# Feed-forward: hand-over from the seven-product input stage to the output projection (early output weights, staggered hidden loads, later residual fetch)

A Trainium2 kernel in Tile, reviewed for correctness before it was run.

## The reference

~~~python
import math
import jax
import jax.numpy as jnp
from jax import lax
import numpy as np
D_MODEL = 1024
BATCH = 1
SEQ = 1024
DEPTH = 2
GRID_W = 64
CTX_LEN = 256
N_EVEN = (DEPTH + 1) // 2
N_ODD = DEPTH // 2
D_CONV = D_MODEL // 2
CONV_WIDTH = 31
D_SSM = D_MODEL // 2
SSM_GROUP = 16
N_SSM_GROUPS = D_SSM // SSM_GROUP
SSM_STATE = 64
DT_MIN = 1e-3
DT_MAX = 1e-1
D_IN_AB = 2 * D_CONV + D_SSM
HEAD_DIM = 128
N_HEADS = D_MODEL // HEAD_DIM
N_KV_HEADS = N_HEADS // 4
AXIS_ROPE_DIM = HEAD_DIM // 2
ROPE_THETA = 10000.0
Q_BLOCK = 128
D_Q = N_HEADS * HEAD_DIM
D_KV = N_KV_HEADS * HEAD_DIM
D_IN_C = D_Q + 2 * D_KV
D_FF = int(math.ceil(8 * D_MODEL / 3 / 256)) * 256
ALPHA = (2 * DEPTH) ** 0.25
OUT_SCALE = (8 * DEPTH) ** -0.25
LN_EPS = 1e-5
RMS_EPS = 1e-6
kernel_name = "hybrid_conv_s5_gqa_dit_block"
def layer_norm(x, g, b):
    x32 = x.astype(jnp.float32)
    mu = jnp.mean(x32, axis=-1, keepdims=True)
    var = jnp.mean(jnp.square(x32 - mu), axis=-1, keepdims=True)
    return ((x32 - mu) * lax.rsqrt(var + LN_EPS)).astype(x.dtype) * g + b
def rms_norm(x, g):
    x32 = x.astype(jnp.float32)
    y = x32 * lax.rsqrt(jnp.mean(jnp.square(x32), axis=-1, keepdims=True) + RMS_EPS)
    return y.astype(x.dtype) * g
def modulate(x, shift, scale):
    return x * (1 + scale) + shift
def swiglu(h, w_in, w_out):
    gate, up = jnp.split(h @ w_in, 2, axis=-1)
    return (jax.nn.silu(gate) * up) @ w_out
def conformer_conv(a_in, conv_w, conv_b, ln_g, ln_b):
    val, gate = jnp.split(a_in, 2, axis=-1)
    a = val * jax.nn.sigmoid(gate)
    pad = CONV_WIDTH // 2
    a = lax.conv_general_dilated(a, conv_w[:, None, :], window_strides=(1,), padding=[(pad, pad)],
                                 dimension_numbers=("NWC", "WIO", "NWC"),
                                 feature_group_count=D_CONV) + conv_b
    return jax.nn.silu(layer_norm(a, ln_g, ln_b))
def _ssm_combine(e1, e2):
    a1, b1 = e1
    a2, b2 = e2
    return a1 * a2, a2 * b1 + b2
def ssm_discretize(lam_re, lam_im, log_dt, b_re, b_im, c_re, c_im):
    lam = lax.complex(lam_re.astype(jnp.float32), lam_im.astype(jnp.float32))
    dt = jnp.exp(log_dt.astype(jnp.float32))[..., None]
    lam_bar = jnp.exp(lam * dt)
    b_mat = lax.complex(b_re.astype(jnp.float32), b_im.astype(jnp.float32))
    b_bar = ((lam_bar - 1.0) / lam)[..., None] * b_mat
    c_mat = lax.complex(c_re.astype(jnp.float32), c_im.astype(jnp.float32))
    return lam_bar, b_bar, c_mat
def ssm_scan(u, lam_bar, b_bar, s0, reverse):
    b, n, _ = u.shape
    ug = u.astype(jnp.float32).reshape(b, n, N_SSM_GROUPS, SSM_GROUP).astype(jnp.complex64)
    bu = jnp.einsum("blgh,gph->blgp", ug, b_bar)
    first = n - 1 if reverse else 0
    bu = bu.at[:, first].add(lam_bar * s0)
    a = jnp.broadcast_to(lam_bar, bu.shape)
    _, s = lax.associative_scan(_ssm_combine, (a, bu), reverse=reverse, axis=1)
    return s
def ssm_readout(u, s_fwd, s_bwd, c_mat, d_skip, w_glu, b_glu):
    b, n, _ = u.shape
    y = jnp.einsum("blgp,ghp->blgh", s_fwd, c_mat[0]) + jnp.einsum("blgp,ghp->blgh", s_bwd, c_mat[1])
    y = jnp.real(y).reshape(b, n, D_SSM) + d_skip.astype(jnp.float32) * u.astype(jnp.float32)
    y = jax.nn.gelu(y.astype(u.dtype))
    return y * jax.nn.sigmoid(y @ w_glu + b_glu)
def conv_ssm_mixer(h_lat, h_ctx, need_ctx, w_in, conv_w, conv_b, conv_ln_g, conv_ln_b,
                   lam_re, lam_im, log_dt, b_re, b_im, c_re, c_im, d_skip, w_glu, b_glu, w_out):
    lam_bar, b_bar, c_mat = ssm_discretize(lam_re, lam_im, log_dt, b_re, b_im, c_re, c_im)
    p_lat = h_lat @ w_in
    p_ctx = h_ctx @ w_in
    u_lat = p_lat[..., 2 * D_CONV:]
    u_ctx = p_ctx[..., 2 * D_CONV:]
    zero = jnp.zeros((h_ctx.shape[0], N_SSM_GROUPS, SSM_STATE), jnp.complex64)
    s_ctx_f = ssm_scan(u_ctx, lam_bar[0], b_bar[0], zero, False)
    s_ctx_b = ssm_scan(u_ctx, lam_bar[1], b_bar[1], zero, True)
    s_lat_f = ssm_scan(u_lat, lam_bar[0], b_bar[0], s_ctx_f[:, -1], False)
    s_lat_b = ssm_scan(u_lat, lam_bar[1], b_bar[1], s_ctx_b[:, 0], True)
    y_lat = jnp.concatenate(
        [conformer_conv(p_lat[..., :2 * D_CONV], conv_w, conv_b, conv_ln_g, conv_ln_b),
         ssm_readout(u_lat, s_lat_f, s_lat_b, c_mat, d_skip, w_glu, b_glu)], axis=-1) @ w_out
    y_ctx = None
    if need_ctx:
        y_ctx = jnp.concatenate(
            [conformer_conv(p_ctx[..., :2 * D_CONV], conv_w, conv_b, conv_ln_g, conv_ln_b),
             ssm_readout(u_ctx, s_ctx_f, s_ctx_b, c_mat, d_skip, w_glu, b_glu)], axis=-1) @ w_out
    return y_lat, y_ctx
def axial_rope_tables(n_tokens):
    rows = n_tokens // GRID_W
    row_idx, col_idx = jnp.meshgrid(jnp.arange(rows, dtype=jnp.float32),
                                    jnp.arange(GRID_W, dtype=jnp.float32), indexing="ij")
    freqs = ROPE_THETA ** (-jnp.arange(0, AXIS_ROPE_DIM, 2, dtype=jnp.float32) / AXIS_ROPE_DIM)
    ang = jnp.concatenate([row_idx.reshape(-1, 1) * freqs, col_idx.reshape(-1, 1) * freqs], axis=-1)
    return jnp.cos(ang), jnp.sin(ang)
def apply_rope(x, cos, sin):
    x32 = x.astype(jnp.float32)
    x1, x2 = jnp.split(x32, 2, axis=-1)
    c = cos[None, :, None, :]
    s = sin[None, :, None, :]
    return jnp.concatenate([x1 * c - x2 * s, x1 * s + x2 * c], axis=-1).astype(x.dtype)
def block_attention(q, k, v):
    b, lq, _, hd = q.shape
    grp = N_HEADS // N_KV_HEADS
    n_blk = lq // Q_BLOCK
    qb = q.reshape(b, n_blk, Q_BLOCK, N_KV_HEADS, grp, hd).transpose(1, 0, 2, 3, 4, 5)
    scale = hd ** -0.5
    def one_block(q_blk):
        s = jnp.einsum("bqkgd,bskd->bkgqs", q_blk, k).astype(jnp.float32) * scale
        p = jax.nn.softmax(s, axis=-1).astype(v.dtype)
        return jnp.einsum("bkgqs,bskd->bqkgd", p, v)
    o = lax.map(one_block, qb)
    return o.transpose(1, 0, 2, 3, 4, 5).reshape(b, lq, N_HEADS * hd)
def attention_mixer(h_lat, h_ctx, need_ctx, cos, sin, w_in, q_norm_g, k_norm_g, w_out):
    b, n, _ = h_lat.shape
    m = h_ctx.shape[1]
    q, k, v = jnp.split(h_lat @ w_in, [D_Q, D_Q + D_KV], axis=-1)
    q = apply_rope(rms_norm(q.reshape(b, n, N_HEADS, HEAD_DIM), q_norm_g), cos, sin)
    k = apply_rope(rms_norm(k.reshape(b, n, N_KV_HEADS, HEAD_DIM), k_norm_g), cos, sin)
    v = v.reshape(b, n, N_KV_HEADS, HEAD_DIM)
    k_ctx, v_ctx = jnp.split(h_ctx @ w_in[:, D_Q:], 2, axis=-1)
    k_ctx = rms_norm(k_ctx.reshape(b, m, N_KV_HEADS, HEAD_DIM), k_norm_g)
    v_ctx = v_ctx.reshape(b, m, N_KV_HEADS, HEAD_DIM)
    o_lat = block_attention(q, jnp.concatenate([k, k_ctx], axis=1), jnp.concatenate([v, v_ctx], axis=1))
    y_lat = o_lat @ w_out
    y_ctx = None
    if need_ctx:
        q_ctx = rms_norm((h_ctx @ w_in[:, :D_Q]).reshape(b, m, N_HEADS, HEAD_DIM), q_norm_g)
        y_ctx = block_attention(q_ctx, k_ctx, v_ctx) @ w_out
    return y_lat, y_ctx
def setup_inputs(seed: int = 0) -> dict:
    key = jax.random.key(seed)
    ks = jax.random.split(key, 32)
    f32 = jnp.float32
    def nrm(k, shape, scale=1.0):
        return scale * jax.random.normal(k, shape, f32)
    gs = (N_EVEN, 2, N_SSM_GROUPS, SSM_STATE)
    n_idx = jnp.arange(SSM_STATE, dtype=f32)
    return {
        "x": nrm(ks[0], (BATCH, SEQ, D_MODEL)),
        "c": nrm(ks[1], (BATCH, D_MODEL)),
        "ctx": nrm(ks[2], (BATCH, CTX_LEN, D_MODEL)),
        "c_ctx": nrm(ks[3], (D_MODEL,)),
        "w_mod": nrm(ks[4], (DEPTH, D_MODEL, 6 * D_MODEL), D_MODEL ** -0.5),
        "b_mod": nrm(ks[5], (DEPTH, 6 * D_MODEL), 0.02),
        "ln_g": 1.0 + nrm(ks[6], (DEPTH, 2, D_MODEL), 0.05),
        "ln_b": nrm(ks[7], (DEPTH, 2, D_MODEL), 0.02),
        "w_in_ab": nrm(ks[8], (N_EVEN, D_MODEL, D_IN_AB), D_MODEL ** -0.5),
        "conv_w": nrm(ks[9], (N_EVEN, CONV_WIDTH, D_CONV), CONV_WIDTH ** -0.5),
        "conv_b": nrm(ks[10], (N_EVEN, D_CONV), 0.02),
        "conv_ln_g": 1.0 + nrm(ks[11], (N_EVEN, D_CONV), 0.05),
        "conv_ln_b": nrm(ks[12], (N_EVEN, D_CONV), 0.02),
        "ssm_lambda_re": -0.5 + nrm(ks[13], gs, 0.02),
        "ssm_lambda_im": jnp.pi * n_idx + nrm(ks[14], gs, 0.02),
        "ssm_log_dt": jax.random.uniform(ks[15], (N_EVEN, 2, N_SSM_GROUPS), f32,
                                         math.log(DT_MIN), math.log(DT_MAX)),
        "ssm_b_re": nrm(ks[16], (N_EVEN, 2, N_SSM_GROUPS, SSM_STATE, SSM_GROUP), (2 * SSM_GROUP) ** -0.5),
        "ssm_b_im": nrm(ks[17], (N_EVEN, 2, N_SSM_GROUPS, SSM_STATE, SSM_GROUP), (2 * SSM_GROUP) ** -0.5),
        "ssm_c_re": nrm(ks[18], (N_EVEN, 2, N_SSM_GROUPS, SSM_GROUP, SSM_STATE), (2 * SSM_STATE) ** -0.5),
        "ssm_c_im": nrm(ks[19], (N_EVEN, 2, N_SSM_GROUPS, SSM_GROUP, SSM_STATE), (2 * SSM_STATE) ** -0.5),
        "ssm_d": nrm(ks[20], (N_EVEN, D_SSM)),
        "ssm_w_glu": nrm(ks[21], (N_EVEN, D_SSM, D_SSM), D_SSM ** -0.5),
        "ssm_b_glu": nrm(ks[22], (N_EVEN, D_SSM), 0.02),
        "w_out_ab": nrm(ks[23], (N_EVEN, D_CONV + D_SSM, D_MODEL), (D_CONV + D_SSM) ** -0.5 * OUT_SCALE),
        "w_in_c": nrm(ks[24], (N_ODD, D_MODEL, D_IN_C), D_MODEL ** -0.5),
        "q_norm_g": 1.0 + nrm(ks[25], (N_ODD, HEAD_DIM), 0.05),
        "k_norm_g": 1.0 + nrm(ks[26], (N_ODD, HEAD_DIM), 0.05),
        "w_out_c": nrm(ks[27], (N_ODD, D_Q, D_MODEL), D_Q ** -0.5 * OUT_SCALE),
        "w_ffn_in": nrm(ks[28], (DEPTH, D_MODEL, 2 * D_FF), D_MODEL ** -0.5),
        "w_ffn_out": nrm(ks[29], (DEPTH, D_FF, D_MODEL), D_FF ** -0.5 * OUT_SCALE),
    }
def reference(x, c, ctx, c_ctx, w_mod, b_mod, ln_g, ln_b, w_in_ab, conv_w, conv_b, conv_ln_g, conv_ln_b,
              ssm_lambda_re, ssm_lambda_im, ssm_log_dt, ssm_b_re, ssm_b_im, ssm_c_re, ssm_c_im,
              ssm_d, ssm_w_glu, ssm_b_glu, w_out_ab, w_in_c, q_norm_g, k_norm_g, w_out_c,
              w_ffn_in, w_ffn_out):
    cos, sin = axial_rope_tables(x.shape[1])
    xc = ctx
    for l in range(DEPTH):
        need_ctx = l < DEPTH - 1
        mod_lat = (jax.nn.silu(c) @ w_mod[l] + b_mod[l])[:, None, :]
        mod_ctx = jax.nn.silu(c_ctx) @ w_mod[l] + b_mod[l]
        sh_m, sc_m, g_m, sh_f, sc_f, g_f = jnp.split(mod_lat, 6, axis=-1)
        csh_m, csc_m, cg_m, csh_f, csc_f, cg_f = jnp.split(mod_ctx, 6, axis=-1)
        h_lat = modulate(x, sh_m, sc_m)
        h_ctx = modulate(xc, csh_m, csc_m)
        if l % 2 == 0:
            e = l // 2
            y_lat, y_ctx = conv_ssm_mixer(h_lat, h_ctx, need_ctx, w_in_ab[e], conv_w[e], conv_b[e],
                                          conv_ln_g[e], conv_ln_b[e], ssm_lambda_re[e], ssm_lambda_im[e],
                                          ssm_log_dt[e], ssm_b_re[e], ssm_b_im[e], ssm_c_re[e], ssm_c_im[e],
                                          ssm_d[e], ssm_w_glu[e], ssm_b_glu[e], w_out_ab[e])
        else:
            o = l // 2
            y_lat, y_ctx = attention_mixer(h_lat, h_ctx, need_ctx, cos, sin, w_in_c[o],
                                           q_norm_g[o], k_norm_g[o], w_out_c[o])
        x = layer_norm(ALPHA * x + g_m * y_lat, ln_g[l, 0], ln_b[l, 0])
        x = layer_norm(ALPHA * x + g_f * swiglu(modulate(x, sh_f, sc_f), w_ffn_in[l], w_ffn_out[l]),
                       ln_g[l, 1], ln_b[l, 1])
        if need_ctx:
            xc = layer_norm(ALPHA * xc + cg_m * y_ctx, ln_g[l, 0], ln_b[l, 0])
            xc = layer_norm(ALPHA * xc + cg_f * swiglu(modulate(xc, csh_f, csc_f), w_ffn_in[l], w_ffn_out[l]),
                            ln_g[l, 1], ln_b[l, 1])
    return x
_drawn_inputs = setup_inputs
def setup_inputs(seed=0):
    import zlib
    import numpy as np
    out = dict(_drawn_inputs(seed))
    spreads = {}
    factors = {'ctx': 8.0,
     'b_mod': 3.438,
     'conv_b': 8.0,
     'conv_ln_g': 8.0,
     'conv_ln_b': 8.0,
     'ssm_lambda_re': 64.0,
     'ssm_lambda_im': 48.304,
     'ssm_log_dt': 64.0,
     'ssm_b_re': 64.0,
     'ssm_b_im': 64.0,
     'ssm_c_re': 64.0,
     'ssm_c_im': 64.0,
     'ssm_b_glu': 55.58,
     'q_norm_g': 8.0,
     'k_norm_g': 8.0}
    for name, (base, spread) in spreads.items():
        noise = np.random.default_rng([zlib.crc32(name.encode()), seed]).standard_normal(out[name].shape)
        drawn = base * np.exp(spread * noise) if base else spread * noise
        out[name] = jnp.asarray(drawn.astype(out[name].dtype))
    for name, factor in factors.items():
        out[name] = (out[name] * factor).astype(out[name].dtype)
    return out
~~~

## The kernel before

This version passed the check below.

Parts that the change does not touch are left out, as marked.

~~~python
import contextlib
import math
import numpy as np
import concourse.bacc as bacc
import concourse.bass as bass
import concourse.tile as tile
from concourse import mybir
from concourse.bass_utils import run_bass_kernel_spmd
F32 = mybir.dt.float32
F32R = mybir.dt.float32r
I32 = mybir.dt.int32
AF = mybir.ActivationFunctionType
ALU = mybir.AluOpType
AX = mybir.AxisListType
D = 1024
KT = 8
NLAT = 1024
NCTX = 256
T = NLAT + NCTX
NG = 32
DFF = 2816
FT = DFF // 128
ALPHA = 4.0 ** 0.25
LN_EPS = 1e-5
RMS_EPS = 1e-6
BLK = ((0, 512), (512, 512), (1024, 256))
HLO = (0, 8192, 16384)
ACO = (0, 4096, 8192)
MAGIC = 12582912.0
COLS = 2370
PK = {}
# ... lines 32 to 39 left out
PK_W = _n
C_MOD = PK_W
C_SC1 = C_MOD + 192
C_LN = C_SC1 + 32
C_ONES = C_LN + 4 * 48
C_EPS = C_ONES + 128
C_R8 = C_EPS + 8
C_HB = C_R8 + 32
C_RQ = C_HB + 4
C_SM = C_RQ + 64
C_END = C_SM + 72
HL = (C_END + 31) // 32 * 32
ACC = HL + 20480
RAW = ACC + 10240
WS = RAW + 2048
TMP = WS + 6144
NTMP = 9
X = TMP + NTMP * 512
X_END = X + 8192
REGIONS = (
    ("const", 0, HL, F32),
    ("hl0", HL, HL + 8192, F32), ("hl1", HL + 8192, HL + 16384, F32), ("hl2", HL + 16384, ACC, F32R),
    ("acc0", ACC, ACC + 4096, F32), ("acc1", ACC + 4096, ACC + 8192, F32), ("acc2", ACC + 8192, RAW, F32),
    ("raw", RAW, WS, F32), ("wsplit", WS, TMP, F32R), ("tmp", TMP, X, F32), ("x", X, X_END - 1024, F32),
    ("xr", X_END - 1024, X_END, F32),
)
PACE = ((5.0, 1.2, 3.0, 6.0, 1.2), (4.0, 1.2, 3.0, 3.0, 1.4), (4.0, 1.2, 4.0, 4.0, 1.2), (3.0, 0.8, 3.0, 2.0, 0.8))
PACE_CONV, PACE_KEYS, PACE_MOD = 6.0, 3.0, 4.0
POOL = (("B12", "B22"), ("B22", "B21"))
PACE_SSM, PACE_ROWS, PACE_OPERANDS = (14.0, 5.0), 8.0, 1.2
LATE, SLOW = 10.0, (4.0, 3.0)
XV = ("pppapppa", "pvpapvpa", "pvpapvpa")
OPERANDS = {"A11": HL, "A12": HL + 4096, "S1": HL + 8192, "S4": HL + 12288, "A22": HL + 16384, "S2": X, "S3": X + 4096}
MEMORY = (
    {"raw": [RAW], "quads": [*range(WS, TMP, 1024), *range(ACC + 1024, ACC + 4096, 1024)], "hidden": [ACC, TMP + 3584]},
    {"raw": [RAW, ACC + 8192], "quads": [*range(WS, TMP, 1024), *range(ACC + 4096, ACC + 8192, 1024)], "hidden": [*range(ACC, ACC + 4096, 1024)]},
)
SLOTS = [OPERANDS[n] + i * 1024 for n in ("A11", "A12", "S4", "S3", "S2", "S1", "A22") for i in range(4)]
class Ring:
    def __init__(self, *offs):
        self.offs, self.i = list(offs), 0
    def next(self):
        self.i += 1
        return self.offs[(self.i - 1) % len(self.offs)]
    def take(self):
        i = self.i % len(self.offs)
        o, self.offs, self.i = self.offs[i], self.offs[i + 1:] + self.offs[:i], 0
        return o
def steps(base, size, n):
    return [base + i * size for i in range(n)]
class Builder:
    def __init__(self, nc, tc, ins, out, sbuf, dram):
# ... lines 92 to 96 left out
        for name, _, _, dt in REGIONS:
            self.epoch(name, dt)
        self.raw = Ring(*steps(RAW, 1024, 2))
        self.ws = Ring(*[(WS + i * 2048, WS + i * 2048 + 1024) for i in range(3)])
        self.tmp = Ring(*steps(TMP, 512, NTMP - 4))
        self.small = Ring(*steps(C_SM, 8, 9))
        self.sum_ring = Ring(*steps(TMP + (NTMP - 4) * 512, 512, 2))
        self.square_ring = Ring(*steps(TMP + (NTMP - 2) * 512, 512, 2))
        self.now, self.tasks, self.ticking = 0.0, [], False
        self.pinned, self.unpinned, self.urgent = [], set(), {}
# ... lines 107 to 116 left out
    def tick(self, us):
# ... lines 118 to 121 left out
        for task in list(self.tasks):
            while task in self.tasks and task[1] <= self.now:
                self.step(task)
        self.ticking = False
    def later(self, other, gen):
        while other in self.tasks:
            yield 2.0
        yield from gen
    def at_once(self, gen):
        while True:
            try:
                next(gen)
            except StopIteration as e:
                return e.value
    def finish(self, *tasks):
        while any(task in self.tasks for task in tasks):
            task = min(self.tasks, key=lambda t: t[1])
            self.now = max(self.now, task[1])
            self.step(task)
    def epoch(self, name, dt):
        a, b = next((a, b) for r, a, b, _ in REGIONS if r == name)
        self.n += 1
        self.tiles[name] = self.sbuf.tile([128, b - a], dt, name=f"{name}_{self.n}", tag=name)
# ... lines 145 to 157 left out
    def psum(self, pairs):
# ... lines 159 to 161 left out
        self.pp = self.stack.enter_context(self.tc.tile_pool(
            name=f"ps{self.n}", bufs=1, space=bass.MemoryType.PSUM, reuse_waits="tile"))
    def ps(self, n=512):
        self.n += 1
        return self.pp.tile([128, 512], F32, name=f"p{self.n}", tag="p", bufs=4 if self.pairs_of_banks else 6)[:, :n]
    def psn(self, n=512):
# ... lines 168 to 170 left out
        return self.pp.tile([128, 512], F32, name=f"n{self.n}", tag="n", bufs=2)[:, :n]
    def ps2(self):
        self.n += 1
        return self.pp.tile([128, 1024], F32, name=f"q{self.n}", tag="q", bufs=2)
    def dram(self, name, shape):
        return self.dpool.tile(shape, F32, name=name)
    def in_order(self, on, engines=("PE", "Activation", "DVE")):
        engines = [getattr(mybir.EngineType, e) for e in engines]
        code = self.nc.cur_bb.bb.instructions
        if on:
            self.pinned.append(len(code))
            return
        last = {}
        for ins in code[self.pinned.pop():]:
            if ins.engine in engines and ins.name not in self.unpinned:
                if ins.engine in last:
                    self.after(ins, last[ins.engine])
                last[ins.engine] = ins
    def give_way(self, lazy=True):
        urgent = self.urgent.get(self.latest().engine)
        if lazy and urgent is not None:
            self.after(self.latest(), urgent)
    def last_of(self, start):
# ... lines 194 to 200 left out
    def loose(self):
        if not self.fixed:
            self.unpinned.add(self.latest().name)
    def latest(self):
        return self.nc.cur_bb.bb.instructions[-1]
    def after(self, ins, other):
        dep = mybir.DependencyInfo(mybir.DependencyClass.NoSync, mybir.DependencyReason.DATA)
        self.tc.add_manual_dep(ins, other.name, dep, reason="in_order")
    def high(self, dst, src, scale=1.0):
        self.nc.scalar.activation(dst.bitcast(F32R), src, AF.Copy, scale=scale)
    def low(self, dst, src, high, eng=None):
        (eng or self.nc.vector).tensor_tensor(dst.bitcast(F32R), src, high, op=ALU.subtract)
    def weights(self, src, eng=None, place=None):
        raw = self.g(self.raw.next(), 1024)
        self.nc.sync.dma_start(raw, src)
        h, lo = (self.g(o, 1024) for o in place or self.ws.next())
        for split in (lambda: self.high(h, raw), lambda: self.low(lo, raw, h, eng)):
            split()
            self.unpinned.add(self.latest().name)
        return h, lo
    def mm3(self, ps, ws, xs, start, stop):
        (wh, wl), (xh, xl) = ws, xs
        for i, (a, b) in enumerate(((wh, xh), (wh, xl), (wl, xh))):
            self.nc.tensor.matmul(
                ps, a.bitcast(F32R), b.bitcast(F32R), start=start and i == 0, stop=stop and i == 2
            )
    def hl(self, nb, k, lo=0, m=None):
# ... lines 228 to 233 left out
    def proj(self, ps, w, nb, ks=range(KT), start=True, stop=True):
        for k in ks:
            sl = slice(k * 128, (k + 1) * 128)
            self.mm3(ps, (w[0][:, sl], w[1][:, sl]), self.hl(nb, k), start and k == ks[0], stop and k == ks[-1])
            self.tick(3 * BLK[nb][1] / COLS)
    def mod(self, layer, which, k, col):
        return self.g(C_MOD + layer * 96 + (which * 8 + k) * 2 + col, 1)
    def mod_round(self, layer, rnd, stage, wait):
        nc = self.nc
        depth = len(stage.offs) // 2
        def load(k):
            parts = []
            for i in range(2):
# ... lines 247 to 249 left out
            return parts
        loads = [load(k) for k in range(depth)]
        yield wait
        ps = self.ps()
        for k in range(KT):
# ... lines 255 to 257 left out
            if k + depth < KT:
                yield 5.0
                loads.append(load(k + depth))
                yield wait
        yield 1.0
# ... lines 263 to 295 left out
    def ln_scalars(self, i, layer, sub, mod_layer=None, which=None):
# ... lines 297 to 299 left out
        bsl = self.pk("lnb", (layer * 2 + sub) * 8, 8)
        if mod_layer is not None:
            m = C_MOD + mod_layer * 96
            sh = self.g(m + which * 16, 16).rearrange("p (k i) -> p k i", i=2)
# ... lines 304 to 341 left out
    def norm(self, nb, i, total, then=None, last=None, wait=0.0):
# ... lines 343 to 348 left out
        mean = self.psn(n)
        self.fixed = lazy and last is None
        self.stat(mean, total)
        self.fixed = False
# ... lines 353 to 365 left out
        r = yield from self.rstd(sq, n, 1.0, 0, pace[3])
        if then is not None:
            nc.scalar.activation(sq, r, AF.Copy)
            yield from then(sq)
            return
        for k in range(KT):
            nc.vector.tensor_tensor(z[k], z[k], r, op=ALU.mult)
            self.give_way(lazy)
            if last is not None:
                gk, bk = self.pk("lng", last * 8 + k, 1), self.pk("lnb", last * 8 + k, 1)
                if k % 2:
# ... lines 377 to 392 left out
    def apply(self, nb, i, dest, r=None):
        for k in range(KT):
            if r is not None:
                z = self.acc(nb, k)
                self.nc.vector.tensor_tensor(z, z, r, op=ALU.mult)
# ... lines 398 to 417 left out
    def second_operands(self, i, res):
        nc = self.nc
        tt = lambda out, x, y, op: nc.vector.tensor_tensor(out, x, y, op=op)
        def then(r):
            for k in range(4):
                for j in (k, k + 4):
                    tt(self.acc(1, j), self.acc(1, j), r, ALU.mult)
                t = [self.t() for _ in range(4)]
                for x, (nb, j) in zip(t, ((1, k), (1, k + 4), (0, k), (0, k + 4))):
                    a, b = self.gains(i, nb, j)
                    if nb:
# ... lines 429 to 446 left out
    def quads(self, layer, f, direct):
        nc = self.nc
        raw = self.g(self.pairs.next(), 2048)
        nc.sync.dma_start(raw, self.ins["w_ffn_in"][layer, f])
        b11, b12, b22, b21 = (raw[:, i * 512:(i + 1) * 512] for i in range(4))
        w = {}
        def split(name, src):
            o = self.quad_ring.next()
            w[name] = h, lo = self.g(o, 512), self.g(o + 512, 512)
            self.high(h, src)
# ... lines 457 to 464 left out
        def sub(out, x, y):
            nc.gpsimd.tensor_tensor(out, x, y, op=ALU.subtract)
            self.hurry()
        sub(raw[:, :1024], raw[:, 512:1536], raw[:, :1024])
        sub(b22, b22, b11)
        sub(b21, b21, b22)
# ... lines 471 to 479 left out
    def ffn(self, layer, before, norm, res, after=None):
        nc = self.nc
        context = layer == 0
        place = MEMORY[layer]
        old = self.ws, self.raw, self.tmp
        first = self.ws.offs[self.ws.i % 3][0]
        self.quad_ring = Ring(*sorted(place["quads"][:6], key=lambda o: (o - first) % 6144), *place["quads"][6:])
        self.pairs, buffers = Ring(*place["raw"]), Ring(*place["hidden"])
        hidden = [self.dram(f"hid{layer}_{f}", [128, 2048]) for f in range(FT)]
        hidden_c = [self.dram(f"hidc_{f}", [128, 1024]) for f in range(FT // 2)] if context else []
        gate, up = self.g(TMP, 1024), self.g(TMP + 1024, 1024)
        (gate1, gate2), (up1, up2) = ((x[:, :512], x[:, 512:]) for x in (gate, up))
        inputs_c = lambda k: (self.g(ACC + 4096 + k * 256, 256), self.g(ACC + 6144 + k * 256, 256))
        self.in_order(True)
        self.finish(before[0])
        following = self.quads(layer, 0, context)
        self.finish(before[1])
        if context:
            self.finish(before[2])
        for r in ("acc0", "acc1"):
            self.epoch(r, F32R)
        if context:
            self.at_once(self.apply(2, 0, inputs_c))
            self.put(res, 2)
            self.epoch("acc2", F32)
        self.tmp = Ring(TMP + 2048)
        if after:
            after = self.spawn(after((ACC + 8192, ACC + 9216)))
        def plain(w, ps, which):
            for half, name in which:
                for k in range(4):
                    sl = slice(k * 128, (k + 1) * 128)
                    self.mm3(ps, (w[name][0][:, sl], w[name][1][:, sl]), inputs_c(half * 4 + k),
                             half == which[0][0] and k == 0, half == which[-1][0] and k == 3)
                self.tick(12 * 256 / COLS)
        def hidden_of_context(f):
            return self.g(TMP + 2048 + f % 2 * 256, 256)
        def gate_of_context(f, w):
            ps = self.ps(256)
            plain(w, ps, ((0, "B11"), (1, "B21")))
            nc.scalar.activation(hidden_of_context(f), ps, AF.Silu)
        def up_of_context(f, w):
            ps = self.ps(256)
            plain(w, ps, ((1, "B22"), (0, "B12")))
            x = hidden_of_context(f)
            nc.vector.tensor_tensor(x, ps, x, op=ALU.mult)
            o = self.g(TMP + 2560 + f % 2 * 512, 512)
            self.high(o[:, :256], x)
            self.low(o[:, 256:], x, o[:, :256])
            nc.sync.dma_start(hidden_c[f // 2][:, f % 2 * 512:f % 2 * 512 + 512], o)
        tt = lambda out, a, b: nc.vector.tensor_tensor(out, a, b, op=ALU.add)
        def hide(f, nb, g, u):
            nc.vector.tensor_tensor(g, g, u, op=ALU.mult)
            o = buffers.next()
            h, lo = self.g(o, 512), self.g(o + 512, 512)
            self.high(h, g)
            self.low(lo, g, h)
            nc.sync.dma_start(hidden[f][:, nb * 1024:(nb + 1) * 1024], self.g(o, 1024))
        for f in range(FT):
            w, rest = following
            rest()
            def multiply(a, b):
                ps = self.ps()
                self.product(ps, a, w[b])
                return ps
            p = multiply("A11", "B11")
            nc.scalar.activation(gate2, p, AF.Copy)
            p = multiply("A12", "B21")
            tt(gate1, p, gate2)
            nc.scalar.activation(gate1, gate1, AF.Silu)
            if context and f:
                gate_of_context(f, w)
            late = multiply("S4", "B22")
            if context and f:
                up_of_context(f, w)
            if 0 < f < FT - 1:
                following = self.quads(layer, f + 1, context)
            seventh = multiply("S3", "T3")
            p = multiply("S2", "T2")
            tt(up1, p, gate2)
            tt(gate2, seventh, up1)
            p = multiply("S1", "T1")
            tt(up2, p, gate2)
            tt(up1, p, up1)
            tt(up1, late, up1)
            if context and f == 0:
                gate_of_context(f, w)
                up_of_context(f, w)
            hide(f, 0, gate1, up1)
            p = multiply("A22", "T4")
            tt(gate2, p, gate2)
            nc.scalar.activation(gate2, gate2, AF.Silu)
            hide(f, 1, gate2, up2)
            if f == 0:
                following = self.quads(layer, 1, context)
        if after:
            self.finish(after)
        for r in ("acc0", "acc1", "acc2"):
            self.epoch(r, F32)
        self.tmp = old[2]
        self.ws = Ring(*[(o, o + 1024) for o in steps(WS, 2048, 3)])
        self.raw = Ring(*steps(RAW, 1024, 2))
        ow = self.ins["w_ffn_out"][layer]
        free, where = list(SLOTS), {}
        blocks = (0, 2, 1) if context else (0, 1)
        todo = [(nb, f) for nb in blocks for f in range(0, FT, 2 if nb == 2 else 1)]
        tasks = {}
        def load():
            if todo and free:
                nb, f = todo.pop(0)
                where[nb, f] = o = free.pop(0)
                nc.sync.dma_start(self.g(o, 1024), hidden_c[f // 2] if nb == 2 else hidden[f][:, nb * 1024:(nb + 1) * 1024])
        def parts_of(nb, f, lo, n):
            o, size = where[nb, f - f % 2 if nb == 2 else f], 512
            if nb == 2:
                o, size = o + f % 2 * 512, 256
            return self.g(o + lo, n), self.g(o + size + lo, n)
        def residual(nb):
            for d in range(0, KT, 2):
                self.fetch(res, nb, d)
                for k in (d, d + 1):
                    a = self.acc(nb, k)
                    o = C_LN + 2 * layer * 48
                    nc.gpsimd.tensor_scalar(a, a, self.g(o + 32 + k, 1), self.g(o + 40 + k, 1), op0=ALU.mult, op1=ALU.add)
        def run(nb, ds, lo, n, last=False, between=None, done=None):
            ps = {}
            for j in range(0, FT, 2):
                wh, wl = self.weights(ow[j:j + 2, :, ds[0] * 128:(ds[-1] + 1) * 128].rearrange("f p n -> p f n"))
                def part(f, d):
                    if f == 0:
                        ps[d] = self.ps(n)
                    o = (f - j) * 512 + (d - ds[0]) * 128
                    self.mm3(ps[d], (wh[:, o:o + 128], wl[:, o:o + 128]), parts_of(nb, f, lo, n), f == 0, f == FT - 1)
                    self.tick(3 * n / COLS)
                def after_tile(f):
                    if last and (nb != 2 or f % 2):
                        free.append(where.pop((nb, f - f % 2 if nb == 2 else f)))
                        load()
                    if between:
                        between(f)
                if j < FT - 2:
                    for f in (j, j + 1):
                        for d in ds:
                            part(f, d)
                        after_tile(f)
                else:
                    for d in ds:
                        for f in (j, j + 1):
                            part(f, d)
                        a = self.acc(nb, d, lo, n)
                        nc.vector.scalar_tensor_tensor(a, ps[d], self.mod(layer, 5, d, 1 if nb == 2 else 0), a, op0=ALU.mult, op1=ALU.add)
                        self.hurry()
                        if done:
                            done(d)
                    for f in (j, j + 1):
                        after_tile(f)
        while todo and free:
            load()
        lower, upper = (0, 1, 2, 3), (4, 5, 6, 7)
        for nb in blocks:
            residual(nb)
            n = BLK[nb][1]
            sums = lambda d: self.add_up(self.acc(nb, d), d, nc.gpsimd)
            if layer == 1 and nb == 1:
                self.last_norm(run, lower, upper)
                break
            run(nb, lower, 0, n, done=sums)
            between = None
            if context and nb == 1:
                def between(f):
                    if f == 8:
                        assert not any(HL <= o < HL + 8192 for o in where.values())
                        self.finish(tasks[0])
                        tasks[0] = self.spawn(self.apply(0, 1, lambda k: self.hl(0, k)))
            run(nb, upper, 0, n, last=True, between=between, done=sums)
            if context and nb == 1:
                tasks[2] = self.spawn(self.later(tasks[2], self.apply(2, 1, lambda k: self.hl(2, k))))
            tasks[nb] = self.spawn(norm(nb, self.total), 0.0 if nb == blocks[-1] else LATE)
        if layer == 1:
            self.finish(*tasks.values())
        self.in_order(False, ("PE",))
        self.ws, self.raw, self.tmp = old
        return tasks
    def last_norm(self, run, lower, upper):
        nc, nb, n, i = self.nc, 1, 256, 3
        z, parts = ([[self.g(o + k * m, n) for k in range(KT)] for o, m in x] for x in (
            ((ACC + ACO[nb], 512), (ACC + ACO[nb] + n, 512)), ((ACC + ACO[2], n), (RAW, n))))
        total = self.g(self.sum_ring.next(), 512)
        mean, mean_square, r, s = [0, 0], [0, 0], [0, 0], [self.g(self.small.next(), 2) for _ in range(2)]
        def centre(h, k):
            nc.vector.tensor_tensor(z[h][k], z[h][k], mean[h], op=ALU.subtract)
            nc.scalar.activation(parts[h][k], z[h][k], AF.Square)
        def pair(h, a, b, eng):
            eng.tensor_tensor(parts[h][a], parts[h][a], parts[h][b], op=ALU.add)
        def squares(h, ks, first=False, last=False):
            if first:
                mean_square[h] = [self.ps(1) for _ in range(2)]
            for k in ks:
                for j in range(2):
                    nc.tensor.matmul(mean_square[h][j], parts[h][k][:, j * 128:(j + 1) * 128], self.g(C_ONES, 1),
                                     start=first and k == ks[0], stop=last and k == ks[-1])
        def root(h):
            for j in range(2):
                nc.scalar.activation(s[h][:, j:j + 1], mean_square[h][j], AF.Sqrt, bias=self.g(C_EPS, 1))
        def invert(h):
            nc.vector.reciprocal(s[h], s[h])
# ... lines 686 to 689 left out
        def results(h, k):
# ... lines 691 to 694 left out
            else:
                nc.scalar.activation(z[h][k], z[h][k], AF.Identity, scale=g, bias=b)
            m = 1 if h and k >= 6 else 2
            if m == 1 or k % 2:
                nc.sync.dma_start(
# ... lines 700 to 718 left out
        def between(f):
# ... lines 720 to 732 left out
            elif f in range(14, 18):
                results(0, 2 * (f - 14))
                results(0, 2 * (f - 14) + 1)
        run(nb, lower, 0, 512, done=add)
        run(nb, upper, 0, n, done=add_half)
        self.in_order(True)
        run(nb, upper, n, n, between=between, done=sum_half)
        for k in range(KT):
            centre(1, k)
# ... lines 742 to 752 left out
TWO_PI = 2 * math.pi
# ... lines 754 to 764 left out
class Ssm:
    def __init__(self, bd):
# ... lines 767 to 772 left out
        self.bc = bd.g(self.bo, 2048)
        self.ready = 0
        bd.nc.sync.dma_start(self.lam, bd.ins["lam"])
        self.kd = [bd.dram(f"kd{i}", [128, 240]) for i in range(8)]
# ... lines 777 to 815 left out
    def prelude(self):
# ... lines 817 to 838 left out
        v.tensor_tensor(ci, ci, den, op=ALU.mult)
        pr, pi = bd.g3(TMP + 3072, 9, NG), bd.g3(TMP + 3584, 9, NG)
        v.memset(pr[:, 0], 1.0)
        v.memset(pi[:, 0], 0.0)
# ... lines 843 to 882 left out
        self.u_ring = Ring(al(776), al(776))
        self.st_o = steps(ACC, 640, 6)
        self.tw = self.st_o[5]
        a1 = Bump(ACC + 4096, ACC + 8192)
        self.v_ring = Ring(a1(1280), TMP + 2048)
        self.c_ring = Ring(a1(1280), TMP + 3328)
        self.win_o = a1(1024)
        self.m_ring = Ring(a1(512), TMP + 1536)
        a2 = Bump(ACC + 8192, ACC + 10240)
        self.w_o = a2(1024)
        self.rep = [bd.g(a2(128), 128) for _ in range(4)]
        self.vt_o = a2(128)
    def matrices(self):
# ... lines 896 to 898 left out
        f = [a.unsqueeze(2).to_broadcast([128, NG, 16]) for a in self.factor]
        self.cmul(self.br, self.bi, cut(0), cut(1), *f, bd.g3(TMP + 2560, NG, 16))
        self.strip_ring = Ring(self.bo, self.bo + 240)
    def zeros(self):
        for o in self.u_ring.offs:
            u = self.bd.g3(o, 4, 194)
            self.nc.gpsimd.memset(u[:, :, 0:1], 0.0)
# ... lines 906 to 959 left out
    def kernels(self, hb, co):
# ... lines 961 to 984 left out
        for s in range(8):
            o = (7 - s) * 16
            nc.sync.dma_start(m[s * 16:(s + 1) * 16], strips[:, 0, :, o:o + 128])
    def load(self, hb):
        bd, nc = self.bd, self.nc
        u = bd.g3(self.u_ring.next(), 4, 194)
# ... lines 991 to 1052 left out
    def run(self):
# ... lines 1054 to 1059 left out
        c.append(self.outputs(1))
        while not self.ready:
            yield 1.0
        u = [self.load(0)]
        yield PACE_SSM[1]
        for hb in range(8):
# ... lines 1066 to 1069 left out
            if hb < 7:
                while self.ready <= (hb + 1) // 2:
                    yield 1.0
                u.append(self.load(hb + 1))
            yield from self.both(self.states(hb, vo), self.kernels(hb + 1, c[hb + 1]) if hb < 7 else iter(()))
            m.append(self.m_o)
# ... lines 1076 to 1082 left out
            yield 0.3
        yield from self.bd.mod_rounds(0, (1,), Ring(*steps(X, 1024, 8)), 4.0)
    @staticmethod
    def both(a, b):
# ... lines 1087 to 1091 left out
class Conv:
    def __init__(self, bd, ad, cd):
# ... lines 1094 to 1098 left out
        self.t_ring = Ring(*[al(640) for _ in range(3)])
        for o in self.a_ring.offs:
            for c in (0, 130, 164):
                bd.nc.gpsimd.memset(bd.g3(o, 8, 166)[:, :, c:c + 2], 0.0)
    def __call__(self, b):
# ... lines 1104 to 1125 left out
        nc.sync.dma_start(self.cd[b].rearrange("t (h g) c -> (t h) g c", g=8), cv)
def mixer0(bd, ssm, load, res):
    nc = bd.nc
    ins = bd.ins
    cs = bd.pk("c")
    nc.scalar.activation(cs, cs, AF.Silu)
    chunks = Ring(*steps(HL + 8192, 2048, 5))
    pieces = Ring(*steps(HL + 18432, 256, 4))
    def chunk(k):
        w = bd.g(chunks.next(), 2048)
# ... lines 1136 to 1167 left out
    bd.in_order(True)
    loads, ws = [chunk(0)], []
    load(0, 0)
    for k in range(1, 3):
        ws.append(bd.weights(ins["w_in_ab"][7 + k]))
        loads.append(chunk(k))
    load(0, 4)
    loads.append(chunk(3))
    ws.append(bd.weights(ins["w_in_ab"][10]))
    loads.append(chunk(4))
    bd.epoch("hl0", F32R)
    ssm.prelude()
    ps0 = [bd.ps() for _ in range(3)]
    for k in range(KT + 1):
# ... lines 1182 to 1186 left out
        if k:
            sl = slice((k - 1) * 128, k * 128)
            for ps, w in zip(ps0, ws):
                bd.mm3(ps, (w[0][:, sl], w[1][:, sl]), bd.hl(0, k - 1), k == 1, k == KT)
    for nb in (1, 2):
        load(nb, 0)
        load(nb, 4)
    nc.sync.dma_start(ssm.bc, ins["bc"])
    bd.in_order(False, ("SP",))
# ... lines 1196 to 1199 left out
    ad, cd = bd.dram("ad", [4, 8, 128, 160]), bd.dram("cd", [4, 8, 128, 162])
    bd.tmp = Ring(*bd.tmp.offs[:3])
    for b in range(4):
        if b:
            ws.append(bd.weights(ins["w_in_ab"][(11, 4, 0)[b - 1]]))
        w = ws[b]
        u = ud[b].rearrange("s p c -> p s c")
        for nb, (off, n) in enumerate(BLK):
            if b < 3 and nb == 0:
                ps = ps0[b]
            else:
# ... lines 1211 to 1224 left out
        if b == 0:
            start = len(nc.cur_bb.bb.instructions)
            ssm.matrices()
            ssm.zeros()
# ... lines 1229 to 1233 left out
            bd.in_order(True)
        ssm.ready = b + 1
    w, w_next = ws[4:]
    for b in range(4):
        wv = w_next if b == 0 else bd.weights(ins["w_in_ab"][b])
        w_next = bd.weights(ins["w_in_ab"][5 + b]) if b < 3 else None
        a = ad[b].rearrange("s p c -> p s c")
        for nb, (off, n) in enumerate(BLK):
# ... lines 1242 to 1260 left out
    bd.psum(False)
    bd.tmp = Ring(*steps(TMP, 512, NTMP - 4))
    bd.epoch("x", F32R)
    bd.epoch("xr", F32)
    r3 = lambda x, nb: x.rearrange("p (s c) -> p s c", s=4 if nb < 2 else 8)
    s4 = lambda nb: slice(nb * 4, nb * 4 + 4) if nb < 2 else slice(0, 8)
    place = {nb: [bd.acc(nb, k) for k in range(8)] for nb in range(3)}
    def load(nb, src, k0, cols):
        for k in range(4):
            nc.sync.dma_start(r3(place[nb][k0 + k], nb), src[k].rearrange("s p c -> p s c")[:, s4(nb), cols])
    for nb in (2, 0, 1):
        load(nb, yd, 4, slice(32, 160) if nb < 2 else slice(0, 32))
    wg = [bd.weights(ins["w_glu"][k]) for k in range(2)]
    def glu(nb):
        n = BLK[nb][1]
# ... lines 1276 to 1321 left out
    for nb in range(3):
        load(nb, cd, 0, slice(0, 128) if nb < 2 else slice(130, 162))
    bd.epoch("hl0", F32R)
    bd.epoch("hl1", F32R)
# ... lines 1326 to 1329 left out
    bd.epoch("xr", F32)
    mods = bd.spawn(bd.mod_rounds(0, (2,), Ring(*steps(X, 1024, 8)), PACE_MOD))
    return out_proj(bd, ins["w_out_ab"], (0, 1, 2), 0, norms, (mods,),
                    lambda d, nb: ins["xt"][d:d + 2, :, BLK[nb][0]:BLK[nb][0] + BLK[nb][1]].rearrange("k p n -> p k n"), lambda k: (ALPHA, 0.0), 0, res)
def out_proj(bd, w_src, blocks, layer, before, mods, residual, scale, i, res):
    nc = bd.nc
    tasks = {}
    for nb in blocks:
# ... lines 1338 to 1340 left out
        if before:
            for d in range(3 if nb == blocks[0] else 0):
                begun.append((bd.weights(w_src[d]), bd.ps(n)))
                bd.proj(begun[d][1], begun[d][0], nb, range(4, 8), stop=False)
            bd.finish(before[nb])
        for d in range(KT):
            if nb == blocks[1] and d == 1:
                bd.finish(*mods)
                bd.ln_scalars(i, layer, 0, layer, 3)
# ... lines 1350 to 1354 left out
            else:
                w, ps = bd.weights(w_src[d]), bd.ps(n)
                bd.proj(ps, w, nb)
            a = bd.acc(nb, d)
            if d % 2 == 0:
                nc.sync.dma_start(bd.g3(ACC + ACO[nb] + d * n, 2, n), residual(d, nb))
            nc.gpsimd.tensor_scalar(a, a, *scale(d), op0=ALU.mult, op1=ALU.add)
            nc.vector.scalar_tensor_tensor(a, ps, bd.mod(layer, 2, d, col), a, op0=ALU.mult, op1=ALU.add)
# ... lines 1363 to 1366 left out
STEPS = """
# ... lines 1368 to 1370 left out
def attention(bd, before, spill, res):
# ... lines 1372 to 1451 left out
    def queries_of(nb, rope):
        off, n = BLK[nb]
        for h in range(8):
            w = bd.weights(ins["w_in_c"][h], nc.gpsimd)
            ps = bd.ps(n)
            bd.proj(ps, w, nb)
# ... lines 1458 to 1471 left out
    def v_weights():
        return [bd.weights(ins["w_v"][i]) for i in range(2)]
    def k_weights():
        return [bd.weights(ins["w_in_c"][8 + kv]) for kv in range(2)]
    tasks = []
    hold = [Ring(*steps(X + 4096, 512, 4))]
    rope = load_rope(X + 6144)
    bd.finish(before[0])
    bd.tmp = Ring(*[TMP + i * 512 for i in (3, 4, 0, 1, 2)])
    bd.epoch("acc0", F32R)
    values_of(0)
    keys_of(0, k_weights(), rope)
    queries_of(0, rope)
    kw = k_weights()
    free = (*bd.sum_ring.offs, *bd.square_ring.offs)
    hold[0] = Ring(*hold[0].offs, *free)
    for nb in (1, 2):
        bd.finish(before[nb])
# ... lines 1490 to 1492 left out
    bd.finish(*tasks)
    hold[0] = Ring(*free)
    bd.epoch("hl2", F32)
    queries_of(1, load_rope(HL + 16384))
    wv = v_weights()
    bd.finish(*tasks)
    pt_ring = Ring(*steps(HL + 8192, 1024, 6))
    q_ring = Ring(*steps(RAW, 512, 4))
    p_ring = Ring(*steps(HL + 16384, 1280, 3), TMP)
    bd.psum(True)
    lat = [bd.ps2() for _ in range(2)]
    turned = [bd.ps() for _ in range(2)]
    ctx, result_ps = bd.ps(), bd.ps(256)
    bd.epoch("raw", F32R)
    pairs = [(blk, h, half) for blk in range(2) for h in range(8) for half in range(2)]
    work = {}
# ... lines 1509 to 1559 left out
    def values(i, kp):
        po = result_ps
        ph, pl = work[i]["hl", kp]
        vals = [value(kp * 2 + j, pairs[i][1] // 4, 128) for j in range(2)]
        todo = [(vals[j][e], ph, j) for j in range(2) for e in range(2)] + [(vals[j][0], pl, j) for j in range(2)]
        for e, (val, part, j) in enumerate(todo):
            nc.tensor.matmul(po, val.bitcast(F32R), part[:, j * 256:(j + 1) * 256].bitcast(F32R),
                             start=kp == 0 and e == 0, stop=kp == 4 and e == 5)
    def result(i):
        blk, h, half = pairs[i]
# ... lines 1570 to 1590 left out
    }
    c_row, rows = bd.g(TMP + 1536, 1024), steps(TMP + 2560, 1024, 2)
    mods = bd.g3(C_MOD + 96, 48, 2)
    nc.sync.dma_start(c_row, bd.c_row)
# ... lines 1595 to 1611 left out
    between = {"LA": rest[:1], "LB": [rest[1], parts[0]], "MB": [rest[2], parts[1], rest[3], parts[2], parts[3]]}
    for i in range(-2, len(pairs) + 4):
        for step in STEPS.split():
            name, behind = step.split("/")
            if 0 <= i - int(behind) < len(pairs):
                act[name](i - int(behind))
                if i == 0:
# ... lines 1619 to 1621 left out
    v.tensor_tensor(mods[:, 16:, 0], mods[:, 16:, 0], bd.pk("bmod", 64, 32), op=ALU.add)
    bd.epoch("raw", F32)
    for h in range(8):
        o = bd.g(query_at(1, h), 512)
# ... lines 1626 to 1637 left out
def kernel_body(bd):
# ... lines 1639 to 1642 left out
    ssm = Ssm(bd)
    def load(nb, k):
        off, n = BLK[nb]
        nc.sync.dma_start(bd.g3(ACC + ACO[nb] + k * n, 4, n),
# ... lines 1647 to 1652 left out
    residuals = [bd.dram(f"res{i}", [KT, 128, T]) for i in range(3)]
    tasks = mixer0(bd, ssm, load, residuals[0])
    def norm1(nb, total):
        if nb == 0:
# ... lines 1657 to 1667 left out
INPUTS = {
    "pack": (128, PK_W), "lam": (128, 96), "bc": (128, 2048), "conv2": (128, NG * 40), "xt": (KT, 128, T),
    "rope": (2, 128, NLAT), "w_mod_first": (KT, 128, 2048), "w_mod": (2, KT, 128, 2048), "w_mod_rows": (48, 128, 1024), "c_rows": (2, 128, 1024), "w_in_ab": (12, 128, 1024), "w_glu": (2, 128, 1024),
    "w_out_ab": (8, 128, 1024), "w_in_c": (10, 128, 1024), "w_v": (2, 128, 1024), "w_out_c": (8, 128, 1024),
    "w_ffn_in": (2, FT, 128, 2048), "w_ffn_out": (2, FT, 128, 1024),
}
def build():
    nc = bacc.Bacc("TRN2", target_bir_lowering=False, num_devices=1)
    ins = {k: nc.dram_tensor(k, list(s), F32, kind="ExternalInput").ap() for k, s in INPUTS.items()}
    out = nc.dram_tensor("out_0_dram", [D, NLAT], F32, kind="ExternalOutput").ap()
    with tile.TileContext(nc, schedule_with_timeline_sim=True) as tc:
        with tc.tile_pool(name="g", bufs=1) as gp, \
                tc.tile_pool(name="d", bufs=1, space=bass.MemoryType.DRAM) as dp:
# ... lines 1681 to 1703 left out
def layout(a):
# ... lines 1705 to 1711 left out
    pack = {
# ... lines 1713 to 1717 left out
        "convb": np.tile(a["conv_b"][0].reshape(NG, 16).T, (8, 1)),
        "d2": np.tile(a["ssm_d"][0].reshape(8, 4, 1, 16), (1, 1, 2, 1)).reshape(8, 128).T,
        "mask": np.tile(np.eye(16, dtype=f32), (8, 1)), "ident": eye,
# ... lines 1721 to 1736 left out
    o["c_rows"] = np.stack([np.tile(c, (128, 1)) for c in (a["c"][0], a["c_ctx"])])
# ... lines 1738 to 1743 left out
    o["w_out_c"] = tiles_in(a["w_out_c"][0])
    w = np.stack([tiles_in(w) for w in a["w_ffn_in"]]).reshape(2, 2, FT, 128, 2, 512)
    o["w_ffn_in"] = np.stack([w[:, i, :, :, j] for i, j in ((0, 0), (1, 0), (1, 1), (0, 1))], axis=3).reshape(2, FT, 128, 2048)
    o["w_ffn_out"] = a["w_ffn_out"].reshape(2, FT, 128, D)
# ... lines 1748 to 1753 left out
~~~

## The change

The change shortens the gap between the feed-forward's input products and its output projection. While the last tile `f == FT - 1` is still multiplying, `begin_last` starts loading and splitting the first three `w_ffn_out` tiles into the quad ring's `wsplit` slots, oldest slot first. `last_weights` caches these tiles until `run` uses them. The hidden tiles are then loaded six ahead and two per weight tile, instead of 28 at once, and the residual is fetched inside `run` at `j == 8`, so that the first matmuls do not queue behind bulk DMA.

~~~diff
--- before.py
+++ after.py
@@ -534,8 +534,22 @@
             h, lo = self.g(o, 512), self.g(o + 512, 512)
             self.high(h, g)
             self.low(lo, g, h)
             nc.sync.dma_start(hidden[f][:, nb * 1024:(nb + 1) * 1024], self.g(o, 1024))
+        ow = self.ins["w_ffn_out"][layer]
+        lower, upper = (0, 1, 2, 3), (4, 5, 6, 7)
+        ready = {}
+        def last_weights(ds, j):
+            if (ds, j) not in ready:
+                ready[ds, j] = self.weights(ow[j:j + 2, :, ds[0] * 128:(ds[-1] + 1) * 128].rearrange("f p n -> p f n"))
+            return ready[ds, j]
+        def begin_last():
+            ring = self.quad_ring
+            i = ring.i % len(ring.offs)
+            o = [x for x in ring.offs[i:] + ring.offs[:i] if WS <= x < TMP]
+            self.ws, self.raw = Ring(*zip(o[0::2], o[1::2])), Ring(*steps(RAW, 1024, 2))
+            for j in range(0, 6, 2):
+                last_weights(lower, j)
         for f in range(FT):
             w, rest = following
             rest()
             def multiply(a, b):
@@ -553,8 +567,10 @@
             if context and f:
                 up_of_context(f, w)
             if 0 < f < FT - 1:
                 following = self.quads(layer, f + 1, context)
+            if f == FT - 1:
+                begin_last()
             seventh = multiply("S3", "T3")
             p = multiply("S2", "T2")
             tt(up1, p, gate2)
             tt(gate2, seventh, up1)
@@ -576,11 +592,8 @@
             self.finish(after)
         for r in ("acc0", "acc1", "acc2"):
             self.epoch(r, F32)
         self.tmp = old[2]
-        self.ws = Ring(*[(o, o + 1024) for o in steps(WS, 2048, 3)])
-        self.raw = Ring(*steps(RAW, 1024, 2))
-        ow = self.ins["w_ffn_out"][layer]
         free, where = list(SLOTS), {}
         blocks = (0, 2, 1) if context else (0, 1)
         todo = [(nb, f) for nb in blocks for f in range(0, FT, 2 if nb == 2 else 1)]
         tasks = {}
@@ -603,9 +616,15 @@
                     nc.gpsimd.tensor_scalar(a, a, self.g(o + 32 + k, 1), self.g(o + 40 + k, 1), op0=ALU.mult, op1=ALU.add)
         def run(nb, ds, lo, n, last=False, between=None, done=None):
             ps = {}
             for j in range(0, FT, 2):
-                wh, wl = self.weights(ow[j:j + 2, :, ds[0] * 128:(ds[-1] + 1) * 128].rearrange("f p n -> p f n"))
+                if (nb, ds) == (0, lower):
+                    load()
+                    load()
+                if ds == lower and j == 8:
+                    residual(nb)
+                wh, wl = last_weights(ds, j)
+                del ready[ds, j]
                 def part(f, d):
                     if f == 0:
                         ps[d] = self.ps(n)
                     o = (f - j) * 512 + (d - ds[0]) * 128
@@ -632,13 +651,11 @@
                         if done:
                             done(d)
                     for f in (j, j + 1):
                         after_tile(f)
-        while todo and free:
+        for _ in range(6):
             load()
-        lower, upper = (0, 1, 2, 3), (4, 5, 6, 7)
         for nb in blocks:
-            residual(nb)
             n = BLK[nb][1]
             sums = lambda d: self.add_up(self.acc(nb, d), d, nc.gpsimd)
             if layer == 1 and nb == 1:
                 self.last_norm(run, lower, upper)
~~~

## The check

The check is the build for the chip, then a run in the instruction-level simulator with its race detector on. The run must end, and the outputs must be finite and agree with the reference within bounds. The ways it can end:

A. it passes
B. a data race: two accesses to the same memory (SBUF, PSUM or DRAM) that nothing orders, a PSUM bank conflict among them
C. a semaphore race: a wait that different increments can meet, or an increment or clear that is not ordered with a wait and can change what the wait sees
D. deadlock or hang: instructions wait on each other for ever, whether the build finds the cycle, the simulator stops, or the run times out
E. NaN or inf turns up in an output or on the way
F. wrong values: finite, but they differ from the reference by more than the check allows
G. a read of memory that was never written or still holds another tile's data, or an access out of bounds
H. the build refuses the kernel: no space, an operand or instruction that the hardware rules do not allow, or a check of the builder such as low-precision accumulation
I. the chip stops the program with an error

## The review, before the run

**Quad slots taken by `begin_last` (highest risk).** `begin_last` runs after `late = multiply("S4", "B22")` and before the products with T3, T2, T1 and T4. `rest()` ran at the top of the trip. `quads` and `rest` are only partly shown, but every `w[name]` gets its slot from `self.quad_ring.next()`. The T operands of f = 21 must therefore already sit in ring slots that PE has yet to read.

`for j in range(0, 6, 2)` emits three `weights` calls, and each writes two 1024-column slots. All six `wsplit` slots are rewritten at that point in the code.

- Layer 0 has 9 slots: six in WS and three at ACC+1024 to ACC+4096. Four T operands are pending, so at least one lies in WS whatever the split order.
- With the B group split before the T group, there are 8 quads a trip and 176 in total, so the next index is 176 mod 9 = 5. The T operands hold indices 172..175 mod 9 = 1, 2, 3, 4, all in WS. The filtered list is 5, 0, 1, 2, 3, 4. Pair (5, 0) is free, but (1, 2) and (3, 4) are the four pending operands.
- Layer 1 has 10 slots and 7 quads a trip, 154 in total, so the next index is 4. The last seven quads hold 7, 8, 9, 0, 1, 2, 3. Only three of these are outside WS, so a T operand is again hit. In the likely order T holds 0..3, and pairs (0, 1) and (2, 3) cover them.

Oldest-first order would be sound if each pair were written after its readers were emitted, but all three writes come first. Tile follows the order of the code for conflicting accesses. The split waits for earlier readers, and `multiply("S3", "T3")` then waits for the split and reads `w_ffn_out` values. There is no race and no missing wait; the operand is simply replaced.

**Size of the error.** The first half of a pair receives the high part of `w_ffn_out`, the second only its small remainder. For f = 21, `up1`, `up2` and `gate2` are wrong, while `gate1` is not. That is 128 of 2816 hidden units, over all latent tokens and in both layers. Roughly 0.2 of the feed-forward output's norm is affected, which is a per cent or more of the result after the residual and the norm. The three-pass split arithmetic suggests far tighter bounds. All values stay finite.

**Raw buffers.** `rest()` should have consumed f = 21's raw data, since the T splits are its last readers. Three weight loads over two RAW slots are ordered by the splits. Safe.

**`ready` counts.** Keys (lower, 0), (lower, 2) and (lower, 4) are created once; `run` reads each and deletes it. Later blocks and the second `upper` pass of `last_norm` reload. Safe.

**Hidden loads.** There are six at first, then two before each of 11 weight tiles, 28 in all, equal to `len(SLOTS)`. Before trip j, 8 + j tiles are loaded and j + 2 are needed. No slot is freed in that pass, so the order of `free` and the assertion in `between` are unchanged.

**Residual.** `if ds == lower and j == 8` precedes the accumulation at j = 20. `last_norm` also passes `lower`, so block 1 gets its residual. The `acc` epochs are only first written later. Safe.

**PSUM and ordering.** No bank use changes. `in_order(False, ("PE",))` pins PE to code order, and the early splits depend on nothing PE does later, so no cycle appears. The shapes of `g(o, 1024)` and the dtype of `wsplit` are unchanged.

**Least trust:** `for j in range(0, 6, 2): last_weights(lower, j)`, emitted ahead of four products that still read those slots.

A 5%, B 1%, C 0.5%, D 2%, E 1%, F 88%, G 1%, H 1%, I 0.5%.

Forecast: F

## The result

The version gave wrong values.

~~~text
output 0 (1, 1024, 1024): relative error 1.686e-01 (under 2e-2 is asked for); farthest at (0, 532, 595): -1.0353819131851196 for 1.3806746006011963
~~~

## The repair

A later version passed the same check. Against the failing version:

~~~diff
--- before.py
+++ after.py
@@ -541,20 +541,18 @@
         def last_weights(ds, j):
             if (ds, j) not in ready:
                 ready[ds, j] = self.weights(ow[j:j + 2, :, ds[0] * 128:(ds[-1] + 1) * 128].rearrange("f p n -> p f n"))
             return ready[ds, j]
         def begin_last():
             ring = self.quad_ring
             i = ring.i % len(ring.offs)
             o = [x for x in ring.offs[i:] + ring.offs[:i] if WS <= x < TMP]
             self.ws, self.raw = Ring(*zip(o[0::2], o[1::2])), Ring(*steps(RAW, 1024, 2))
-            for j in range(0, 6, 2):
-                last_weights(lower, j)
         for f in range(FT):
             w, rest = following
             rest()
             def multiply(a, b):
                 ps = self.ps()
                 self.product(ps, a, w[b])
                 return ps
             p = multiply("A11", "B11")
             nc.scalar.activation(gate2, p, AF.Copy)
@@ -564,31 +562,36 @@
             if context and f:
                 gate_of_context(f, w)
             late = multiply("S4", "B22")
             if context and f:
                 up_of_context(f, w)
             if 0 < f < FT - 1:
                 following = self.quads(layer, f + 1, context)
             if f == FT - 1:
                 begin_last()
+                last_weights(lower, 0)
             seventh = multiply("S3", "T3")
             p = multiply("S2", "T2")
             tt(up1, p, gate2)
             tt(gate2, seventh, up1)
+            if f == FT - 1:
+                last_weights(lower, 2)
             p = multiply("S1", "T1")
             tt(up2, p, gate2)
             tt(up1, p, up1)
             tt(up1, late, up1)
             if context and f == 0:
                 gate_of_context(f, w)
                 up_of_context(f, w)
             hide(f, 0, gate1, up1)
             p = multiply("A22", "T4")
+            if f == FT - 1:
+                last_weights(lower, 4)
             tt(gate2, p, gate2)
             nc.scalar.activation(gate2, gate2, AF.Silu)
             hide(f, 1, gate2, up2)
             if f == 0:
                 following = self.quads(layer, 1, context)
         if after:
             self.finish(after)
         for r in ("acc0", "acc1", "acc2"):
             self.epoch(r, F32)
~~~

## Which parts matter

Each of these was run through the same check:

- only the part of the repair at lines 550 to 551 (from `for j in range(0, 6, 2):`) of the failing version: passed the check
- only the part of the repair at lines 573 to 573 (from `seventh = multiply("S3", "T3")`) of the failing version: gave wrong values, as before
- only the part of the repair at lines 577 to 577 (from `p = multiply("S1", "T1")`) of the failing version: gave wrong values, as before
- only the part of the repair at lines 586 to 586 (from `tt(gate2, p, gate2)`) of the failing version: gave wrong values, as before

## Why

**The cause.** On the trip `f == FT - 1`, `begin_last()` is called after `late = multiply("S4", "B22")`. Its loop `for j in range(0, 6, 2): last_weights(lower, j)` then emits three `weights` calls. Each call takes a pair of `wsplit` slots, writes 1024 columns with `high` and 1024 with `low`, so all six slots between WS and TMP are rewritten there.

Four products of the same trip come later in the code: `multiply("S3", "T3")`, `multiply("S2", "T2")`, `multiply("S1", "T1")` and `multiply("A22", "T4")`. Their right-hand operands were split into quad-ring slots earlier. The ring has only three slots outside WS in layer 0 and four in layer 1.

**The count.** Part of `quads` is left out. The count below assumes that the B operands are split before the T operands, eight a trip in layer 0 and seven in layer 1.

- Layer 0: 176 splits over 9 slots leave the index at 5. The T operands of f = 21 sit at 1, 2, 3, 4. The new pairs are (5, 0), (1, 2), (3, 4).
- Layer 1: 154 splits over 10 slots leave the index at 4. The T operands sit at 0, 1, 2, 3. The new pairs are (4, 5), (0, 1), (2, 3).

The first pair is free and the other two hold exactly the pending operands. Tile takes dependencies from code order. The later matmuls therefore wait for the new split and read `w_ffn_out` values, and every access is ordered.

**The message.** `gate1` needs only B11 and B21 and stays right. `up1`, `up2` and `gate2` are wrong for this tile of 128 hidden units, in both layers. The T operands are differences (`sub(b22, b22, b11)` and its neighbours), and the seven-product scheme relies on the products cancelling. With one replaced, the shared terms carried in `gate2` and `up1` stay behind uncancelled. The values are finite, and the tool reports 1.686e-01 against 2e-2. The farthest token, 532, lies in the second block, where both `gate2` and `up2` are wrong.

**The repair.** Removing the loop (lines 550 to 551) is the cure: that part alone passed. The three tiles are then created by `last_weights(ds, j)` inside `run`, after all the products have been emitted. This corrects the order of write and read; it does not hide anything from the check.

The three inserted calls are not needed for right values. They bring back the early loading at safe places: the first pair before the T products, the second after T3 and T2, the third after T1 and T4. Each alone left the values wrong, because with the loop still present `if (ds, j) not in ready` makes the inserted call do nothing. That the full repair passes agrees with the count above and, if the count holds, puts T3 and T2 in the second pair and T1 and T4 in the third.

The pass with the loop removed also clears the two rings set in `begin_last`, the staggered hidden loads and the residual at `j == 8`. In that run each `ready` entry is made and deleted in the same trip of `run`; the cache filled ahead of `run` is exercised by the full repair, which passed.

**Not settled.** No run separates the two layers, or the second pair from the third, so their shares of the error are unknown. The slot order inside `quads` rests on the assumption above and on the repair's placement. How far the lost cancellation enlarges the error was not measured.

## On a chip

The same wrong values would be expected on a chip: the built program orders the overwrite before the four products, so the tensor engine would read output weights in place of the T operands, with no error raised. This rests on the order in the code; no run on a chip is shown.

## The review in hindsight

The forecast was right, and for the right cause. The deciding step was to count ring positions against the products still to come, and to see that "all three writes come first" although oldest-first order is only safe if each pair is written after its readers.

The estimate of size was weak. The review put the damage at "a per cent or more of the result" and leaned on "The three-pass split arithmetic suggests far tighter bounds". The bound was 2e-2, so one per cent would have passed; the measured error was 1.686e-01.

It scaled by the share of hidden units, 128 of 2816, as if the wrong units kept their normal size. The printed code gives reasons to expect more, though no run measured how much each adds: `sub(raw[:, :1024], raw[:, 512:1536], raw[:, :1024])` builds differences, and `tt(up1, p, gate2)` and `tt(gate2, seventh, up1)` add products meant to cancel. A replaced operand leaves those terms in place, and `hide` multiplies a wrong gate by a wrong up value in block 1. Layer 0's error also passes through layer 1.

## What to carry to other kernels

When a prefetch moves ahead of the last uses of a shared ring, list the operands still to be read after the new point in the code and compute their slot indices with the real slot counts. Oldest-first order protects only as many slots as are already free; each further write must be emitted after the last reader of its slot. Automatic synchronisation keeps the order in which conflicting accesses to one tile are written in the code, so a write placed too early in that tile gives ordered, silent, wrong values, and a race detector has nothing to report.
